# A change to a kernel

A Trainium2 kernel in raw Bass. Each change is traced through the code before it is run; then its result is given, and at the end why.

## The inputs

From the reference program:

~~~python
D_MODEL = 1024
BATCH = 1
SEQ = 512
DEPTH = 2
DEC_BATCH = 8
DEC_SEQ = 16
PAST_LEN = 128
CHUNK = 64
EPS = 1e-6
BRANCHES = 4
A_HEADS = 8
A_KV_HEADS = 2
A_GROUP = A_HEADS // A_KV_HEADS
A_HEAD_DIM = 64
WINDOW = 128
A_WIN_CHUNKS = WINDOW // CHUNK
A_SCALE = A_HEAD_DIM ** -0.5
N_BUCKETS = 32
MAX_DISTANCE = 128
POOL_WINDOWS = (2, 4, 8, 16)
POOL_GROUPS = 4
POOL_GROUP_DIM = 128
POOL_WIDTH = POOL_GROUPS * POOL_GROUP_DIM
POOL_HIST = max(POOL_WINDOWS) - 1
C_HEADS = 8
C_Q_RANK = 256
C_KV_RANK = 128
C_NOPE_DIM = 64
C_ROPE_DIM = 32
C_V_DIM = 64
C_SCALE = (C_NOPE_DIM + C_ROPE_DIM) ** -0.5
ROPE_BASE = 10000.0
Q_BLOCK = 128
CONV_WIDTH = 512
CONV_K = 31
D_FF = -(-8 * D_MODEL // (3 * 256)) * 256
IN_SIZES = (A_HEADS * A_HEAD_DIM, A_KV_HEADS * A_HEAD_DIM, A_KV_HEADS * A_HEAD_DIM, POOL_WIDTH,
            C_Q_RANK, C_KV_RANK, C_ROPE_DIM, 2 * CONV_WIDTH, BRANCHES * D_MODEL)
IN_COLS = sum(IN_SIZES)
kernel_name = 'hybrid_streaming_encoder_step'
~~~

The reference program's inputs, by name, type and shape:

~~~text
x_prompt: float32 [1, 512, 1024]
x_sample: float32 [8, 16, 1024]
cache_mla_ckv: float32 [2, 8, 128, 128]
cache_mla_kpe: float32 [2, 8, 128, 32]
cache_swa_k: float32 [2, 8, 128, 2, 64]
cache_swa_v: float32 [2, 8, 128, 2, 64]
state_pool: float32 [2, 8, 15, 512]
state_conv: float32 [2, 8, 30, 512]
norm_mix: float32 [2, 1024]
norm_ffn: float32 [2, 1024]
norm_final: float32 [1024]
w_in: float32 [2, 1024, 6816]
swa_sinks: float32 [2, 8]
rel_bias: float32 [32, 8]
w_o_a: float32 [2, 512, 1024]
w_pool: float32 [2, 4, 128, 128]
pool_scale: float32 [2, 512]
w_o_b: float32 [2, 512, 1024]
c_q_norm: float32 [2, 256]
w_uq: float32 [2, 256, 768]
c_kv_norm: float32 [2, 128]
w_uk: float32 [2, 128, 512]
w_uv: float32 [2, 128, 512]
w_o_c: float32 [2, 512, 1024]
conv_w: float32 [2, 31, 512]
conv_b: float32 [2, 512]
conv_ln_g: float32 [2, 512]
conv_ln_b: float32 [2, 512]
w_o_d: float32 [2, 512, 1024]
w_out: float32 [2, 1024, 1024]
w_ff_gate: float32 [2, 1024, 2816]
w_ff_up: float32 [2, 1024, 2816]
w_ff_down: float32 [2, 2816, 1024]
~~~

## The kernel

This version passes the check below. Parts that the changes do not touch are left out, as marked.

~~~python
import math
from contextlib import ExitStack
import concourse.bass as bass
import numpy as np
from concourse import mybir
F32 = mybir.dt.float32
F32R = mybir.dt.float32r
ACT = mybir.ActivationFunctionType
ALU = mybir.AluOpType
AX = mybir.AxisListType
P = 128
L = 2
DM = 1024
KT = DM // P
NP = 512
NB, NQ = 8, 16
NS = NB * NQ
T = NP + NS
HALF = T // 2
PT1 = NP - HALF
PAST = 128
SK = PAST + NQ
EPS = 1e-6
CHUNK = 64
NH, NKV, GRP, HD = 8, 2, 4, 64
A_SCALE = HD ** -0.5
C_SCALE = (64 + 32) ** -0.5
SKEYS = 64 + NQ
TAPS = 31
CH, PH = TAPS - 1, 15
NBUCKET = 32
RELW = 192
# ... lines 33 to 37 left out
BIG = float(2.0 ** 100)
# ... lines 39 to 42 left out
CB = 4 * NH + NB
# ... lines 44 to 85 left out
    for name, bank in u:
# ... lines 87 to 90 left out
BANK, N_BANK_USES, BANK_TOTAL = _bank_uses()
FF_CHUNKS = (8, 8, 6)
# ... lines 93 to 96 left out
        self.load, self.part, self.cols, self.summed, self.count = load, part, cols, summed, count
# ... lines 98 to 100 left out
    def add(load, part, cols, summed=None):
# ... lines 102 to 118 left out
        first = plain
# ... lines 120 to 136 left out
        for _ in range(KT):
            unit(n)
    return ops, loads, quads, units, plain, sums
FF_OPS, FF_LOADS, FF_QUADS, FF_UNITS, N_PLAIN, N_SUMS = _ff_operands()
# ... lines 141 to 144 left out
    def __init__(self, sem, per_layer, credit=0):
        self.sem, self.per, self.credit = sem, per_layer, credit
    def at(self, layer, k):
        return layer * self.per + (k + self.credit)
def encoder(nc, io):
    ctx = ExitStack()
    with ctx:
        base = -(-nc.sbuf_base // 64) * 64
        def sb(name, shape, dt, offset):
            size = -(-int(np.prod(shape[1:])) * 4 // 32) * 32
            assert base + offset + size <= nc.sbuf_usable_end, (name, offset + size)
            return nc.alloc_sbuf_tensor_at(name, shape, dt, offset=base + offset), offset + size
        at = 0
        h_hi, at = sb("h_hi", [P, KT, T], F32R, at)
        h_lo, at = sb("h_lo", [P, KT, T], F32R, at)
# ... lines 160 to 164 left out
        for s in range(2):
            w_hi[s], at = sb(f"w_hi{s}", [P, UW], F32R, at)
            w_lo[s], at = sb(f"w_lo{s}", [P, UW], F32R, at)
            if s == 0:
                raw[2], _ = sb("w_raw2", [P, UW], F32, at - 2 * UW * 4)
                raw[3], _ = sb("w_raw3", [P, UW], F32, at - UW * 4)
            else:
                t_sum[F_SUM3], _ = sb("w_sum3", [P, HW], F32, at - 2 * UW * 4)
                t_sum[F_SUM2], _ = sb("w_sum2", [P, HW], F32, at - 2 * UW * 4 + HW * 4)
                t_sum[F_SUM4], _ = sb("w_sum4", [P, HW], F32, at - UW * 4)
        x, at = sb("x", [P, KT, T], F32, at)
        ident, at = sb("ident", [P, P], F32, at)
# ... lines 177 to 183 stand in the diff
        gfin, at = sb("gain_final", [P, KT], F32, at)
        pinv, at = sb("pool_first", [P, 4, 16], F32, at)
        eps, at = sb("eps", [P, 1], F32, at)
        sg, at = sb("gate", [P, T], F32, at)
        t2a, at = sb("prod0", [P, T], F32, at)
        t2b, at = sb("prod1", [P, T], F32, at)
        t2 = [t2a, t2b]
        sq_at = at
        sq0, at = sb("square0", [P, T], F32, at)
        sq1, at = sb("square1", [P, T], F32, at)
        sq = [sq0, sq1]
        rstd, at = sb("rstd", [P, T], F32, at)
        ff_at = at
        wuq, at = sb("w_uq", [P, 2, NH * P], F32, at)
        wuk, at = sb("w_uk", [P, NH, P], F32, at)
        wuv, at = sb("w_uv", [P, NH * 64], F32, at)
        wpl_at = at
        wpl, at = sb("w_pool", [P, 4, P], F32, at)
        kTs_at = at
        kTs, at = sb("k_sample", [P, NB, SKEYS], F32, at)
        Vs_at = at
# ... lines 205 to 212 stand in the diff
        cvp, oe = sb("conv_prompt", [P, 4, CH + NP], F32, o)
        cvs, oe = sb("conv_sample", [P, 4, NB, CH + NQ], F32, oe)
        pool_at = oe
# ... lines 216 to 222 stand in the diff
        kper_at = o
# ... lines 224 to 237 stand in the diff
        kh, qh = [None] * 2, [None] * 2
# ... lines 239 to 248 stand in the diff
        assert o <= q_at
        oTs, _ = sb("o_latent_sample", [P, NH, NS], F32, cq_at)
# ... lines 251 to 253 left out
        S, PT = [sq0, sq1], [t2b, rstd]
# ... lines 255 to 279 left out
        late, _ = sb("act_late", [P, 4, HALF], F32, sq_at)
# ... lines 281 to 283 left out
        relb, _ = sb("rel_bias_sb", [NBUCKET, NH], F32, R)
        hot, _ = sb("bucket_hot", [NBUCKET, RELW], F32, R + 64)
        relv, _ = sb("rel_values", [NH, RELW], F32, R + 64 + RELW * 4)
        G = [ctx.enter_context(nc.psum_tensor(f"gemm{s}", [P, 2, 512], F32)) for s in range(2)]
        QX, QV, QY, QW = G[0][:, 0, 0:HALF], G[0][:, 1, 0:HALF], G[1][:, 0, 0:HALF], G[1][:, 1, 0:HALF]
        B = {b: ctx.enter_context(nc.psum_tensor(f"side{b}", [P, 512], F32)) for b in range(4, 8)}
        QZ = B[6][:, 0:HALF]
        def sem(name):
            return ctx.enter_context(nc.semaphore(name))
        def signal(name, per, credit=0):
            return Signal(sem(name), per, credit)
# ... lines 295 to 301 left out
        passed = {e: sem(f"waits_passed_{e}") for e in ("pool", "pe", "dve")}
        w_loaded = [signal(f"w_loaded{s}", UNITS // 2 * 16) for s in range(2)]
        w_high = signal("w_high", 2 * UNITS)
        w_split = signal("w_split", 2 * UNITS, 4)
# ... lines 306 to 312 stand in the diff
        sq_used = signal("sq_used", 4)
# ... lines 314 to 320 left out
        wts_loaded = signal("small_weights_loaded", 64)
# ... lines 322 to 329 left out
        pooled = signal("pooled", 4)
# ... lines 331 to 343 stand in the diff
        a_exp = signal("a_exp", 10)
# ... lines 345 to 351 stand in the diff
        o_split = signal("o_split", 16)
# ... lines 353 to 382 left out
        def window_out(t):
            return qT[:, 0:4 * NP].rearrange("p (n t q) -> p n t q", t=4, q=64)[:, :, t, :]
        def window_out_s(t):
            return oc[:, t * NS:(t + 1) * NS]
# ... lines 387 to 389 left out
            return (2 + 2 * j, 3 + 2 * j) if j < 4 else (6 + j,)
# ... lines 391 to 396 stand in the diff
            return slice(0, CUT * P), slice(CUT * P, width)
        def f_slot(t):
            return (f_hi01[:, t, :], f_lo01[:, t, :]) if t < 2 else (hu_hi[:, t - 2, :], hu_lo[:, t - 2, :])
        def ff_operand(n):
            op = FF_OPS[n]
            if op.summed in (None, F_SUM1):
                src = raw[op.load % 4][:, op.part * HW:op.part * HW + op.cols]
# ... lines 404 to 413 left out
        def evacuated(eng, l, name):
            _, bank, k = BANK[name]
# ... lines 416 to 419 left out
        def _(eng):
# ... lines 421 to 426 left out
            for l in range(L):
                def one(name):
                    return layer_of(io[name], l)
                eng.wait_ge(h_ready.sem, h_ready.at(l, 0))
                eng.wait_ge(outs.sem, outs.at(l, 0))
                eng.dma_start(vec[:, :], one("vec")).then_inc(vec_loaded.sem, 16)
# ... lines 433 to 437 left out
                    unit(s, s, layer_of(io["ws_in"], l * A_UNITS + s), UW)
# ... lines 439 to 445 stand in the diff
                        unit(i * 2 + s, s, layer_of(io["ws_in"], l * A_UNITS + i * 2 + s), UW)
                eng.dma_start(kTs[:, :, 0:64], one("k_full")[:, :, 64:128]).then_inc(cache_loaded.sem, 16)
                eng.dma_start(Vs[0:64, :, :], one("v_tok")).then_inc(cache_loaded.sem, 16)
                eng.dma_start(ccT[:, :, :], one("ckv_t")).then_inc(cache_loaded.sem, 16)
                eng.dma_start(cct[:, :, :], one("ckv_tok")).then_inc(cache_loaded.sem, 16)
                eng.dma_start(kpc[:, :, :], one("kpe_t")).then_inc(cache_loaded.sem, 16)
# ... lines 452 to 457 left out
                eng.dma_start(wukt[:, :], one("w_ukt")).then_inc(wukt_loaded.sem, 16)
# ... lines 459 to 463 left out
                for r, (width, _, _) in enumerate(FF_LOADS):
# ... lines 465 to 468 left out
                    else:
                        _, plain, sums = FF_LOADS[r - 4]
# ... lines 471 to 481 left out
        def _(eng):
# ... lines 483 to 508 left out
        def _(eng):
# ... lines 510 to 543 left out
            for l in range(L):
# ... lines 545 to 570 left out
                def colsum(name, tiles, waits, square=None):
                    for n, tile in enumerate(tiles):
                        waits(n)
                        for hf, cols in halves:
                            if n == 0:
                                fill(l, (name, hf))
                            mm = eng.matmul(B[4 + hf][:, 0:HALF], ones[:, :], tile[:, cols],
# ... lines 578 to 588 left out
                for g in range(4):
                    eng.wait_ge(pooled.sem, pooled.at(l, g + 1))
                    if g == 0:
                        eng.wait_ge(wts_loaded.sem, wts_loaded.at(l, 64))
                    for hf, cols in halves:
                        bank = fill(l, ("pool", g, hf))
                        eng.matmul(bank[:, 0:HALF], wpl[:, g, :], pld[:, cols], start=True, stop=True)\
                           .then_inc(side.sem, 1)
# ... lines 597 to 604 left out
                for hf, cols in halves:
                    bank = fill(l, ("kpe", hf))
                    eng.matmul(bank[:, 0:HALF], dup[:, :], kper[:, cols], start=True, stop=True)\
                       .then_inc(side.sem, 1)
# ... lines 609 to 618 stand in the diff
                new_rows(0)
                for n in (1, 2, 3, 0, 4, 5, 6, 7):
# ... lines 621 to 623 left out
                    mm = eng.transpose(bank[0:w, (n % 4) * P:(n % 4 + 1) * P],
                                       vT[:, 64 * (n + 1) - w:64 * (n + 1)], ident[:, :])
                    if n in (0, 7):
                        mm.then_inc(side.sem, 1)
                new_rows(1)
                def a_scores(j):
# ... lines 630 to 650 stand in the diff
                    mm.then_inc(side.sem, 1)
                def a_turn(j):
# ... lines 653 to 655 left out
                    if j == 0:
                        eng.sem_inc(passed["pe"], 1)
                    for c in range(4):
                        mm = eng.transpose(bank[0:w, c * P:(c + 1) * P], S[j % 2][:, c * w:(c + 1) * w], ident[:, :])
                    mm.then_inc(side.sem, 1)
                def a_values(j):
# ... lines 662 to 664 left out
                    if j == 0:
                        eng.sem_inc(passed["pe"], 1)
                    for kv in range(2):
                        part = slice(64 * kv, 64 * kv + 64)
                        if j < 8:
                            mm = eng.matmul(bank[part, 0:256], vwin[j // 4][0:w, j % 4, part],
                                            PT[j % 2][0:w, 256 * kv:256 * kv + 256], start=True, stop=True)
                        else:
                            for c in range(4):
                                mm = eng.matmul(bank[part, 64 * c:64 * c + 64], Vs[:, 4 * (j - 8) + c, part],
# ... lines 675 to 680 stand in the diff
                    evacuated(eng, l, name)
                eng.wait_ge(cache_loaded.sem, cache_loaded.at(l, 80))
                a_scores(0)
                for j in range(10):
                    if j + 1 == 8:
                        evacuated(eng, l, ("new", 0))
# ... lines 687 to 699 left out
                def queries(h, hf):
                    bank = fill(l, ("Cq", h, hf))
                    for k in range(2):
                        mm = eng.matmul(bank[:, 0:HALF], wuq[:, k, h * P:(h + 1) * P], cq[:, k, halves[hf][1]],
                                        start=(k == 0), stop=(k == 1))
                    mm.then_inc(side.sem, 1)
                def keys(h):
# ... lines 707 to 717 stand in the diff
                    eng.matmul(bank[:, :], ckvT[:, t * P:(t + 1) * P], wuv[:, :], start=True, stop=True)\
                       .then_inc(side.sem, 1)
# ... lines 720 to 726 left out
                values_out(3)
# ... lines 728 to 734 stand in the diff
                    tile = 4 if h == 0 else 0
                    def merge_step():
                        nonlocal tile
                        n = next(spread)
                        merge_tiles(2 * KT + h, tile, tile + n)
# ... lines 740 to 747 stand in the diff
                        bank = fill(l, ("Ct", h, i))
# ... lines 749 to 755 stand in the diff
                            fill(l, ("Cv", h))
                            if h == 0:
# ... lines 758 to 764 stand in the diff
                    evacuated(eng, l, ("Ck", h))
                    if h == 1:
                        eng.wait_ge(kh_rope.sem, kh_rope.at(l, 2))
# ... lines 768 to 797 left out
                    values(3).then_inc(side.sem, 1)
                    merge_step()
                evacuated(eng, l, ("Cl", NH - 1))
                def s_scores(b):
                    bank = fill(l, ("Ss", b))
                    new = slice(NP + NQ * b, NP + NQ * (b + 1))
# ... lines 804 to 818 stand in the diff
                    if b + 1 < NB:
                        s_scores(b + 1)
                    merge_tiles(3 * KT, b, b + 1)
# ... lines 822 to 828 stand in the diff
                evacuated(eng, l, ("Sv", NB - 2))
                evacuated(eng, l, ("Sv", NB - 1))
                bank = fill(l, "Su")
                for h in range(NH):
                    part = slice(64 * (h % 2), 64 * (h % 2) + 64)
                    mm = eng.matmul(bank[part, (h // 2) * P:(h // 2 + 1) * P], wuv[:, 64 * h:64 * h + 64],
                                    oTs[:, h, :], start=True, stop=True)
                mm.then_inc(side.sem, 1)
# ... lines 837 to 852 left out
                def ff_unit(u, right, ready=None):
                    n, dst = FF_UNITS[u], G[u % 2]
                    psum(u % 2, FF_G0 + u // 2)
                    for part in range(2):
                        tiles, wh, wl = weights(n + part)
                        for k in range(tiles):
# ... lines 859 to 862 left out
                            for t, (w, r) in enumerate(((wh, hi), (wh, lo), (wl, hi))):
                                for hf, cols in halves:
                                    mm = eng.matmul(dst[:, hf, 0:HALF], w[:, cut], r[:, cols],
# ... lines 866 to 868 left out
                def block_product(n, dst, act, fresh):
                    _, wh, wl = weights(n)
                    for k in range(4):
                        cut = slice(k * P, (k + 1) * P)
                        for t, (w, r) in enumerate(((wh, ah), (wh, al), (wl, ah))):
                            mm = eng.matmul(dst, w[:, cut], r[act][:, k, :], start=fresh and k == 0 and t == 0,
# ... lines 875 to 910 left out
                for c, size in enumerate(FF_CHUNKS):
# ... lines 912 to 915 left out
                    first, pair = sum(FF_CHUNKS[0:c]), ff_pairs(c)[-1]
                    for m in range(KT):
# ... lines 918 to 923 left out
                        ff_unit(u, f_slot, (lambda k: eng.wait_ge(ff_ready.sem, ff_ready.at(l, first + k + 1)))
                                if m == 0 else None)
                        u += 1
            layer_norm_sum(L, 0)
        def filled(eng, l, name):
            eng.wait_ge(side.sem, side.at(l, BANK[name][0]))
# ... lines 930 to 937 stand in the diff
                eng.sem_inc(b_free[b].sem, 1)
            eng.sem_inc(outs.sem, 1)
# ... lines 940 to 969 left out
            for l in range(L):
# ... lines 971 to 993 left out
                for i in range(4):
                    g, free = take(2 * i)
# ... lines 996 to 999 left out
                for i in range(4):
                    g, free = take(8 + i)
# ... lines 1002 to 1014 left out
                def copy_unit(u, dst, rows=P):
                    g, free = take(u)
                    for hf, cols in halves:
                        eng.activation(dst[0:rows, cols], g[0:rows, hf, 0:HALF], ACT.Copy).then_inc(free, 1)
                eng.dma_start(io["x_park"], x[:, :, :]).then_inc(x_parked.sem, 16)
                copy_unit(12, ckvT)
                copy_unit(13, kper, 64)
# ... lines 1022 to 1029 stand in the diff
                    g, free = take(18 + t)
                    q = qT[:, 0:4 * NP].rearrange("p (n t q) -> p n t q", t=4, q=64)[:, :, t, :]
                    qs = qT[:, 4 * NP:4 * T].rearrange("p (b t q) -> p b t q", t=4, q=NQ)[:, :, t, :]
                    eng.activation(q[:, 0:HALF // 64, :], g[:, 0, 0:HALF].rearrange("p (n q) -> p n q", q=64),
                                   ACT.Copy).then_inc(free, 1)
                    eng.activation(q[:, HALF // 64:8, :], g[:, 1, 0:PT1].rearrange("p (n q) -> p n q", q=64), ACT.Copy)
# ... lines 1036 to 1042 stand in the diff
                eng.dma_start(out("o_k_s")[:, :, 0:PAST - NQ], out("k_full")[:, :, NQ:PAST]).then_inc(outs.sem, 16)
                eng.dma_start(out("o_v_s")[:, :, 0:PAST - NQ], out("v_full")[:, :, NQ:PAST]).then_inc(outs.sem, 16)
# ... lines 1045 to 1049 left out
                def branch_high(br, prompt, sample):
                    eng.wait_ge(unit_done.sem, unit_done.at(l, A_UNITS + 2 * KT * br))
                    for t in range(4):
                        eng.activation(as_part(br, o_hi[:, t, 0:NP]), prompt(t), ACT.Copy)
                        eng.activation(o_hi[:, t, NP:T], sample(t), ACT.Copy).then_inc(o_high.sem, 1)
# ... lines 1055 to 1077 left out
                eng.dma_start(out("o_ckv"), ckvT[:, :]).then_inc(outs.sem, 16)
                squares(l, 2, lambda k: cq[:, k, :], 5, lambda k: read_unit(eng, l, 14 + k))
                for t in range(4):
# ... lines 1081 to 1084 left out
                    eng.activation(o_hi[:, t, :], y[:, t, :], ACT.Copy).then_inc(o_high.sem, 1)
                stds(l, lambda hf: ("cqn", hf), 2 * P)
# ... lines 1087 to 1101 stand in the diff
                eng.activation(vwin[0][:, 1:4, :].rearrange("p t c -> p (t c)"), bank[:, P:4 * P], ACT.Copy)\
                   .then_inc(freed(("vwin", 0)), 1)
                bank = filled(eng, l, ("vwin", 1))
                eng.activation(vwin[1][:, :, :].rearrange("p t c -> p (t c)"), bank[:, :], ACT.Copy)\
                   .then_inc(freed(("vwin", 1)), 1)
                new_rows(1)
                def a_exps(j):
                    w = 4 * awidth(j)
                    eng.wait_ge(a_shift.sem, a_shift.at(l, j + 1))
                    eng.activation(S[j % 2][:, 0:w], S[j % 2][:, 0:w], ACT.Exp).then_inc(a_exp.sem, 1)
# ... lines 1112 to 1114 left out
                for j in range(10):
# ... lines 1116 to 1123 left out
                    eng.activation(PT[j % 2][0:w, 0:512], bank[0:w, :], ACT.Copy).then_inc(freed(("At", j)), 1)
                    bank = filled(eng, l, ("Av", j))
                    if j < 8:
                        eng.activation(qT[:, 256 * j:256 * j + 256], bank[:, 0:256], ACT.Copy)\
# ... lines 1128 to 1134 stand in the diff
                    if len(n) > 1:
                        merge_gate(n[1])
# ... lines 1137 to 1139 left out
                for t in range(4):
                    bank = filled(eng, l, ("V", t))
                    eng.activation(v_tok[t][:, :], bank[:, :], ACT.Copy).then_inc(freed(("V", t)), 1)
                eng.wait_ge(o_split.sem, o_split.at(l, 12))
                def c_exp(n, name, w):
                    eng.wait_ge(c_nmax.sem, c_nmax.at(l, n + 1))
                    bank = filled(eng, l, name)
                    eng.activation(S[n % 2][:, 0:w], bank[:, 0:w], ACT.Exp, bias=stat(n, 16, 1), scale=C_SCALE,
                                   accum_out=stat(n, 17, 1)).then_inc(freed(name), 1)
# ... lines 1149 to 1156 left out
                for h in range(NH):
# ... lines 1158 to 1173 left out
                    part = slice(64 * (h % 2), 64 * (h % 2) + 64)
                    bank = filled(eng, l, ("Cv", h))
                    eng.activation(cout[part, h // 2, 0:NP], bank[part, :], ACT.Copy).then_inc(freed(("Cv", h)), 1)
                def s_out(b):
                    bank = filled(eng, l, ("Sv", b))
                    eng.activation(oTs[:, :, NQ * b:NQ * b + NQ], heads(bank[:, 0:P]), ACT.Copy)\
                       .then_inc(freed(("Sv", b)), 1)
                c_exp(4 * NH, ("Ss", 0), SK)
                for b in range(NB):
# ... lines 1183 to 1190 stand in the diff
                bank = filled(eng, l, "Su")
                eng.activation(cout[:, :, NP:T], bank[:, :].rearrange("p (t q) -> p t q", t=4), ACT.Copy)\
                   .then_inc(freed("Su"), 1)
# ... lines 1194 to 1210 left out
                def cast(n):
# ... lines 1212 to 1219 left out
                    src, hi, _ = ff_operand(n)
# ... lines 1221 to 1330 left out
        def _(eng):
# ... lines 1332 to 1359 left out
            for l in range(L):
                eng.wait_ge(vec_loaded.sem, vec_loaded.at(l, 16))
                scaled(l, 0, lambda hf: ("norm", 0, hf))
                for k in range(KT):
# ... lines 1364 to 1366 left out
                    eng.scalar_tensor_tensor(t2[k % 2][:, :], x[:, k, :], gain, rstd[:, :], ALU.mult, ALU.mult)\
# ... lines 1368 to 1371 left out
                eng.wait_ge(rel_parked, 16 * 4)
# ... lines 1373 to 1378 stand in the diff
                    if i == 0:
                        eng.wait_ge(hist_loaded.sem, hist_loaded.at(l, 32))
                    g = G[1]
                    eng.tensor_tensor(cvp[:, i, CH:CH + HALF], sg[:, 0:HALF], g[:, 0, 0:HALF], ALU.mult)\
                       .then_inc(g_free[1].sem, 1)
                    eng.tensor_tensor(cvp[:, i, CH + HALF:CH + NP], sg[:, HALF:NP], g[:, 1, 0:PT1], ALU.mult)
                    eng.tensor_tensor(cvs[:, i, :, CH:CH + NQ], heads(sg[:, NP:T]), heads(g[:, 1, PT1:HALF]), ALU.mult)\
                       .then_inc(g_free[1].sem, 1)
                def refill(l, name):
                    _, bank, k = BANK[name]
                    eng.wait_ge(b_free[bank].sem, b_free[bank].at(l, k))
                def conv(first, last):
                    for n in range(first, last):
# ... lines 1392 to 1415 left out
                        ins = eng.scalar_tensor_tensor(dst, src, w, acc, ALU.mult, ALU.add)
# ... lines 1417 to 1459 left out
                for t in range(4):
                    for hf, cols in halves:
                        bank = filled(eng, l, ("lnm", hf))
                        ins = eng.scalar_tensor_tensor(y[:, t, cols], bank[:, 0:HALF], -1.0 / (4 * P), y[:, t, cols],
# ... lines 1464 to 1482 left out
                def merge(n, m, first=False):
# ... lines 1484 to 1488 left out
                    if first:
                        for hf, cols in halves:
                            ins = eng.tensor_tensor(acc[:, cols], sg[:, cols], G[1][:, hf, 0:HALF], ALU.mult)
                            ins.then_inc(g_free[1].sem, 1)
                        eng.wait_ge(g_free[1].sem, g_free[1].at(l, n * 2 + (A_UNITS + 2)))
                        eng.sem_inc(merged.sem, 1)
# ... lines 1495 to 1505 left out
                for t in range(2):
                    eng.scalar_tensor_tensor(cq[:, t, :], cq[:, t, :], vec[:, V_CQN + t:V_CQN + t + 1], rstd[:, :],
                                             ALU.mult, ALU.mult).then_inc(cq_ready.sem, 1)
                eng.wait_ge(x_parked.sem, x_parked.at(l, 16))
# ... lines 1510 to 1518 stand in the diff
                    bank = filled(eng, l, ("As", j))[:, 0:4 * w].rearrange("p (c k) -> p c k", c=4)
                    s = S[j % 2][:, 0:4 * w].rearrange("p (c k) -> p c k", c=4)
# ... lines 1521 to 1528 left out
                    eng.scalar_tensor_tensor(s, bank, scale, bias, ALU.mult, ALU.add).then_inc(freed(("As", j)), 1)
# ... lines 1530 to 1541 left out
                def a_back(j):
# ... lines 1543 to 1553 left out
                    eng.tensor_tensor(s, s, dn.unsqueeze(2).to_broadcast([P, 4, w]), ALU.mult).then_inc(a_norm.sem, 1)
                eng.wait_ge(bias_loaded.sem, bias_loaded.at(l, 16 * (2 + NH)))
                a_front(0)
                for j in range(10):
# ... lines 1558 to 1560 left out
                    for n in a_merges(j):
                        if n == KT:
                            branch_low(BRANCH_B, pool_out, pool_out_s)
                        merge(n, n % KT, first=n < KT)
                branch_low(BRANCH_A, window_out, window_out_s)
                eng.wait_ge(o_split.sem, o_split.at(l, 12))
                for s in range(2):
# ... lines 1568 to 1573 stand in the diff
                def c_back(n, name, w):
                    evacuated(eng, l, name)
                    eng.reciprocal(stat(n, 18, 1), stat(n, 17, 1)).then_inc(c_step.sem, 1)
                    eng.wait_ge(c_step.sem, c_step.at(l, c_order[("b", n)]))
                    eng.tensor_scalar(S[n % 2][:, 0:w], S[n % 2][:, 0:w], stat(n, 18, 1), None, ALU.mult)\
# ... lines 1579 to 1588 stand in the diff
                    if b + 1 < NB:
                        seq.append(("f", 4 * NH + b + 1))
                    seq.append(("b", 4 * NH + b))
                c_order = {name: k + 1 for k, name in enumerate(seq)}
                def queries(h, hf):
                    bank = filled(eng, l, ("Cq", h, hf))
                    if hf == 0:
                        eng.tensor_tensor(qh[h % 2][:, 0:HALF], bank[:, 0:HALF], cs[:, 0:HALF], ALU.mult)\
# ... lines 1597 to 1604 stand in the diff
                for h in range(NH):
# ... lines 1606 to 1819 left out
def lay_out(d):
    c = np.ascontiguousarray
    cat = np.concatenate
# ... lines 1823 to 1830 left out
    qa, ka, va, ub, cq, ckv, kpe, ud, gate = (w[:, :, a:b] for a, b in (
        (0, 512), (512, 640), (640, 768), (768, 1280), (1280, 1536), (1536, 1664), (1664, 1696), (1696, 2720),
        (2720, 6816)))
# ... lines 1834 to 1867 left out
    def kv(a):
# ... lines 1869 to 1871 left out
    kpt = d["cache_mla_kpe"].transpose(0, 3, 1, 2)
    cnt = np.minimum(2 ** (np.arange(4) + 1)[:, None], np.arange(16)[None, :] + 1).astype(np.float32)
    out = {
        "x": xs.reshape(T, KT, P).transpose(2, 1, 0),
        "ws_in": np.stack(u, 1).reshape(L * A_UNITS, P, UW),
        "ws_gate": cat([tiles(gate[:, :, DM * g:DM * g + DM]) for g in order], 1).reshape(L * M_PAIRS, P, UW),
        "ws_proj": cat([tiles(p) for p in proj], 1).reshape(L * M_PAIRS, P, 4 * P),
        "ws_out": tiles(d["w_out"]).reshape(L * KT, P, UW),
# ... lines 1880 to 1886 stand in the diff
        "vec": vec,
        "g_final": d["norm_final"].reshape(KT, P).T,
        "k_full": kv(d["cache_swa_k"]), "v_full": kv(d["cache_swa_v"]),
# ... lines 1890 to 1901 stand in the diff
    return {k: c(v) for k, v in out.items()}
def kernel(**inputs):
# ... lines 1904 to 1906 left out
    arrays = lay_out({k: np.asarray(v) for k, v in inputs.items()})
# ... lines 1908 to 1919 left out
    ckv, kpe = r["o_ckv"].swapaxes(1, 2), r["o_kpe"].swapaxes(1, 2)
# ... lines 1921 to 1927 left out
~~~

## The check

Each version is built for the chip and then run in the instruction-level simulator with its race detector on. The run must end, and the outputs must be finite and agree with the reference within bounds. A version can fail by a data race, a semaphore race, a deadlock, NaN or inf, wrong values, a read of memory that it has not written, or a refusal by the build. The simulator fills memory that was never written with NaN and refuses most reads of bytes that still belong to an earlier tile.

## Change 1, to the kernel above

~~~diff
--- before.py
+++ after.py
@@ -177,7 +177,7 @@
         ones, at = sb("ones", [P, P], F32, at)
         dup, at = sb("dup", [64, P], F32, at)
         cs, at = sb("cos_sin", [P, T], F32, at)
-        qh1_at = at
+        bias_p_at = at
         bias_p, at = sb("bias_prompt", [P, 4, P], F32, at)
         bias_s, at = sb("bias_sample", [P, SKEYS], F32, at)
         vec, at = sb("vec", [P, NVEC], F32, at)
@@ -205,8 +205,8 @@
         Vs, at = sb("v_sample", [SKEYS, NB, P], F32, at)
         ccT, at = sb("ckv_cache_t", [P, NB, PAST], F32, at)
         cct, at = sb("ckv_cache_tok", [P, NB, P], F32, at)
-        kpc, at = sb("kpe_cache", [64, NB, PAST], F32, at)
-        ntk, at = sb("ckv_new_tok", [NQ, NB, P], F32, at)
+        kpc, at = sb("kpe_cache", [P, NB, PAST], F32, at)
+        ntk, at = sb("ckv_new_tok", [P, NB, P], F32, at)
         R = at
         o = R
         y, o = sb("conv_out", [P, 4, T], F32, o)
@@ -216,7 +216,7 @@
         pbp, oe = sb("pool_prompt", [P, 4, PH + NP], F32, oe)
         pbs, q_at = sb("pool_sample", [P, 4, NB, PH + NQ], F32, oe)
         qT, o = sb("q_window", [P, 4 * T], F32, q_at)
-        kT, o = sb("k_window", [P, NP], F32, o)
+        kT, o = sb("k_window", [P, 2, NP], F32, o)
         v_at = o
         vT, o = sb("v_window", [P, T], F32, o)
         ckvT, o = sb("ckv", [P, T], F32, o)
@@ -224,14 +224,12 @@
         kper, o = sb("kpe_raw", [64, T], F32, o)
         cq_at = o
         cq, o = sb("cq", [P, 2, T], F32, o)
-        v_tok = [sb("v_tok_0", [P, NH * 64], F32, o)[0], sb("v_tok_1", [P, NH * 64], F32, Vs_at)[0],
+        v_tok = [sb("v_tok_0", [P, NH * 64], F32, bias_p_at)[0], sb("v_tok_1", [P, NH * 64], F32, Vs_at)[0],
                  sb("v_tok_2", [P, NH * 64], F32, Vs_at + NP * 4)[0], sb("v_tok_3", [P, NH * 64], F32, kTs_at)[0]]
         o_lo, o = sb("o_lo", [P, 4, T], F32R, R)
         o_hi, o = sb("o_hi", [P, 4, T], F32R, o)
-        kpeT, o = sb("kpe", [64, T], F32, o)
+        kpeT, o = sb("kpe", [P, T], F32, o)
         small, o = sb("softmax_stats", [P, 64], F32, o)
-        mask_q, o = sb("mask_queries", [1, P], F32, o)
-        mask_k, o = sb("mask_keys", [1, CHUNK], F32, o)
         assert o <= pool_at
         vwin = [sb("v_tok0", [P, 4, P], F32, kper_at)[0], sb("v_tok1", [P, 4, P], F32, wpl_at)[0]]
         oc, _ = sb("o_window_sample", [P, 512], F32, v_at)
@@ -239,10 +237,9 @@
         kh[0], o = sb("k_head0", [P, NP], F32, q_at)
         kh[1], o = sb("k_head1", [P, NP], F32, o)
         qh[0], o = sb("q_head0", [P, NP], F32, o)
-        qh[1], _ = sb("q_head1", [P, NP], F32, qh1_at)
-        qns, o = sb("q_nope_sample", [P, NS], F32, o)
+        qh[1], o = sb("q_head1", [P, NP], F32, o)
         qls, o = sb("q_latent_sample", [P, NB, NH, NQ], F32, o)
-        qps, o = sb("q_rope_sample", [64, NB, NH, NQ], F32, o)
+        qps, o = sb("q_sample", [P, NB, NH, NQ], F32, o)
         assert o <= v_at + T * 4
         cout, o = sb("o_latent_heads", [P, 4, T], F32, pool_at)
         wukt, o = sb("w_uk_t", [P, NH * 64], F32, o)
@@ -306,7 +303,6 @@
         part_done = signal("part_done", UNITS, 2)
         unit_done = signal("unit_done", UNITS, 2)
         g_free = [signal(f"gemm_read{s}", 2 * USES, 1) for s in range(2)]
-        pe_step = signal("pe_row_tile", 8)
         side = signal("side_filled", N_BANK_USES)
         b_free = {b: signal(f"side_read{b}", BANK_TOTAL[b], 1) for b in range(4, 8)}
         sq_ready = signal("sq_ready", 23, KT)
@@ -331,13 +327,13 @@
         ckv_ready = signal("ckv_ready", 1)
         cq_ready = signal("cq_ready", 2)
         kpe_rot = signal("kpe_rotated", 1)
-        masks = signal("mask_rows", 1)
+        pads = signal("pads_zeroed", 3)
         wukt_loaded = signal("w_uk_t_loaded", 16)
         kh_rope = signal("keys_rope_rows", 2)
         x_parked = signal("x_parked", 16)
         x_back = [signal(f"x_back{s}", 16) for s in range(2)]
         hist_out = signal("histories_out", 16 * 4)
-        kv_out = signal("keys_values_out", 16 * 4)
+        kv_out = signal("keys_values_out", 16 * 5)
         outs = signal("outs", 16 * 4, 1)
         a_shift = signal("a_shifted", 10)
         a_sinkd = signal("a_sink_diff", 10)
@@ -345,7 +341,7 @@
         a_esink = signal("a_exp_sink", 10)
         a_step = signal("a_step", 50)
         a_norm = signal("a_probs", 10)
-        c_step = signal("c_step", 2 * CB)
+        c_step = signal("c_step", 2 * CB + 4 * NH)
         c_nmax = signal("c_negmax", CB)
         c_norm = signal("c_probs", CB)
         o_high = signal("o_high", 16)
@@ -391,6 +387,8 @@
         def layer_of(ap, i):
             dims = " ".join("abcdef"[:len(ap.shape) - 2])
             return ap[bass.ds(i, 1)].rearrange(f"z y {dims} -> (z y) {dims}")
+        def heads(ap):
+            return ap.rearrange("p (h q) -> p h q", q=NQ)
         def whole(t):
             return t[(slice(None),) * len(t.shape)]
         def parts(width):
@@ -439,7 +437,7 @@
                 eng.wait_ge(op_done.sem, op_done.at(l, 0))
                 eng.dma_start(wpl[:, :, :], one("w_pool")).then_inc(wts_loaded.sem, 16)
                 eng.dma_start(wuq[:, :, :], one("w_uq")).then_inc(wts_loaded.sem, 16)
-                eng.dma_start(wuk[64:128, :, :], one("w_uk")).then_inc(wts_loaded.sem, 16)
+                eng.dma_start(wuk[:, :, :], one("w_uk")).then_inc(wts_loaded.sem, 16)
                 eng.dma_start(wuv[:, :], one("w_uv")).then_inc(wts_loaded.sem, 16)
                 with eng.Fori(1, A_UNITS // 2) as i:
                     for s in range(2):
@@ -609,10 +607,11 @@
                 eng.wait_ge(ckv_ready.sem, ckv_ready.at(l, 1))
                 def new_rows(half):
                     bank = fill(l, ("new", half))
+                    tokens = [slice(NP + NQ * b, NP + NQ * b + NQ) for b in range(4 * half, 4 * half + 4)]
                     for n in range(4):
-                        tokens = slice(NP + NQ * (4 * half + n), NP + NQ * (4 * half + n) + NQ)
-                        eng.transpose(bank[0:NQ, n * P:(n + 1) * P], ckvT[:, tokens], ident[:, :])
-                        mm = eng.matmul(bank[64:SKEYS, n * P:(n + 1) * P], vT[:, tokens], ident[:, :],
+                        eng.transpose(bank[0:NQ, n * P:(n + 1) * P], ckvT[:, tokens[n]], ident[:, :])
+                    for n in range(4):
+                        mm = eng.matmul(bank[64:SKEYS, n * P:(n + 1) * P], vT[:, tokens[n]], ident[:, :],
                                         start=True, stop=True)
                     mm.then_inc(side.sem, 1)
                 read_unit(eng, l, 17)
@@ -630,21 +629,16 @@
                     bank, w = fill(l, ("As", j)), awidth(j)
                     if j >= 8:
                         eng.sem_inc(passed["pe"], 1)
-                    for c in range(4):
-                        for kv in range(2):
-                            part = slice(64 * kv, 64 * kv + 64)
-                            if j < 8:
-                                if c // 2 != kv:
-                                    continue
-                                if c == 2:
-                                    mm.then_inc(pe_step.sem, 1)
-                                    eng.wait_ge(pe_step.sem, pe_step.at(l, j + 1))
-                                    eng.sem_inc(passed["pe"], 1)
-                                mm = eng.matmul(bank[:, c * w:(c + 1) * w],
-                                                qT[part, 256 * j + P * (c % 2):256 * j + P * (c % 2) + P],
-                                                kT[part, 64 * (j + 1) - w:64 * (j + 1)], start=True, stop=True)
-                            else:
-                                b = 4 * (j - 8) + c
+                    if j < 8:
+                        out = bank[:, 0:4 * w].rearrange("p (v c k) -> p v c k", v=2, c=2)
+                        for c in range(2):
+                            mm = eng.matmul(out[:, :, c, :], qT[:, 256 * j + P * c:256 * j + P * c + P],
+                                            kT[:, :, 64 * (j + 1) - w:64 * (j + 1)], start=True, stop=True)
+                    else:
+                        for c in range(4):
+                            b = 4 * (j - 8) + c
+                            for kv in range(2):
+                                part = slice(64 * kv, 64 * kv + 64)
                                 mm = eng.matmul(bank[part, c * w:(c + 1) * w],
                                                 qT[part, 4 * NP + 64 * b:4 * NP + 64 * b + 64],
                                                 kTs[part, b, :], start=True, stop=True)
@@ -675,6 +669,7 @@
                                                 PT[j % 2][0:w, P * c + 64 * kv:P * c + 64 * kv + 64],
                                                 start=True, stop=True)
                     mm.then_inc(side.sem, 1)
+                eng.wait_ge(pads.sem, pads.at(l, 3))
                 read_unit(eng, l, 20)
                 read_unit(eng, l, 21)
                 for name in (("vwin", 0), ("vwin", 1)):
@@ -707,11 +702,12 @@
                     bank = fill(l, ("Ck", h))
                     if h == 0:
                         eng.wait_ge(wukt_loaded.sem, wukt_loaded.at(l, 16))
-                    eng.matmul(bank[64:128, :], wukt[:, 64 * h:64 * h + 64], ckvT[:, 0:NP], start=True, stop=True)\
+                    rows, first = (bank[64:128, :], 0) if h == 0 else (bank[:, :], 64 * h - 64)
+                    eng.matmul(rows, wukt[:, first:64 * h + 64], ckvT[:, 0:NP], start=True, stop=True)\
                        .then_inc(side.sem, 1)
                 def sample_queries(h):
                     bank = fill(l, ("Cl", h))
-                    eng.matmul(bank[:, 0:NS], wuk[64:128, h, :], qns[64:128, :], start=True, stop=True)\
+                    eng.matmul(heads(bank[:, 0:NS]), wuk[:, h, :], qps[:, :, h, :], start=True, stop=True)\
                        .then_inc(side.sem, 1)
                 def values_out(t):
                     bank = fill(l, ("V", t))
@@ -728,7 +724,6 @@
                 keys(0)
                 merge_tiles(2 * KT, 3, 4)
                 sample_queries(0)
-                eng.wait_ge(masks.sem, masks.at(l, 1))
                 eng.wait_ge(kh_rope.sem, kh_rope.at(l, 1))
                 for h in range(NH):
                     spread = iter((1, 0, 1, 1, 0, 1, 1, 0, 1, 0, 1, 1) if h == 0 else (1,) * 12)
@@ -740,8 +735,7 @@
                         tile += n
                     def scores(i):
                         bank, w = fill(l, ("Cs", h, i)), P * (i + 1)
-                        eng.matmul(bank[:, 0:w], qh[h % 2][:, P * i:w], kh[h % 2][:, 0:w], start=True, stop=False)
-                        eng.matmul(bank[:, w - CHUNK:w], mask_q[:, :], mask_k[:, :], start=False, stop=True)\
+                        eng.matmul(bank[:, 0:w], qh[h % 2][:, P * i:w], kh[h % 2][:, 0:w], start=True, stop=True)\
                            .then_inc(side.sem, 1)
                     def turn(i):
                         eng.wait_ge(c_norm.sem, c_norm.at(l, 4 * h + i + 1))
@@ -749,7 +743,7 @@
                         for k in range(i + 1):
                             mm = eng.transpose(bank[:, k * P:(k + 1) * P], S[i % 2][:, k * P:(k + 1) * P], ident[:, :])
                         mm.then_inc(side.sem, 1)
-                    part = slice(64 * (h % 2), 64 * (h % 2) + 64)
+                    two = slice(P * (h // 2), P * (h // 2) + P)
                     def values(i):
                         evacuated(eng, l, ("Ct", h, i))
                         if i == 0:
@@ -758,7 +752,7 @@
                                 for t in range(4):
                                     evacuated(eng, l, ("V", t))
                         for k in range(i + 1):
-                            mm = eng.matmul(B[6][part, i * P:(i + 1) * P], v_tok[k][:, 64 * h:64 * h + 64],
+                            mm = eng.matmul(B[6][:, i * P:(i + 1) * P], v_tok[k][:, two],
                                             PT[i % 2][:, k * P:(k + 1) * P], start=(k == 0), stop=(k == i))
                         return mm
                     ahead = h + 1 < NH
@@ -804,15 +798,15 @@
                     ql = qls[:, b, :, :].rearrange("p h q -> p (h q)")
                     qp = qps[:, b, :, :].rearrange("p h q -> p (h q)")
                     eng.matmul(bank[:, 0:PAST], ql, ccT[:, b, :], start=True, stop=False)
+                    eng.matmul(bank[:, PAST:PAST + NQ], ql, ckvT[:, new], start=True, stop=False)
                     eng.matmul(bank[:, 0:PAST], qp, kpc[:, b, :], start=False, stop=True)
-                    eng.matmul(bank[:, PAST:PAST + NQ], ql, ckvT[:, new], start=True, stop=False)
-                    eng.matmul(bank[:, PAST:PAST + NQ], qp, kpeT[0:64, new], start=False, stop=True)\
+                    eng.matmul(bank[:, PAST:PAST + NQ], qp, kpeT[:, new], start=False, stop=True)\
                        .then_inc(side.sem, 1)
                 def s_values(b):
                     evacuated(eng, l, ("St", b))
                     bank = fill(l, ("Sv", b))
                     eng.matmul(bank[:, 0:P], cct[:, b, :], PT[b % 2][:, 0:P], start=True, stop=False)
-                    eng.matmul(bank[:, 0:P], ntk[:, b, :], PT[b % 2][0:NQ, P:2 * P], start=False, stop=True)\
+                    eng.matmul(bank[:, 0:P], ntk[:, b, :], PT[b % 2][:, P:2 * P], start=False, stop=True)\
                        .then_inc(side.sem, 1)
                 s_scores(0)
                 for b in range(NB):
@@ -822,7 +816,7 @@
                     eng.wait_ge(c_norm.sem, c_norm.at(l, 4 * NH + b + 1))
                     bank = fill(l, ("St", b))
                     eng.transpose(bank[:, 0:P], S[b % 2][:, 0:PAST], ident[:, :])
-                    eng.transpose(bank[0:NQ, P:2 * P], S[b % 2][:, PAST:PAST + NQ], ident[:, :]).then_inc(side.sem, 1)
+                    eng.transpose(bank[:, P:2 * P], S[b % 2][:, P:2 * P], ident[:, :]).then_inc(side.sem, 1)
                     if b:
                         s_values(b - 1)
                 s_values(NB - 1)
@@ -930,8 +924,6 @@
             return B[BANK[name][1]]
         def freed(name):
             return b_free[BANK[name][1]].sem
-        def heads(ap):
-            return ap.rearrange("p (h q) -> p h q", q=NQ)
         @block.scalar
         def _(eng):
             for b in range(4, 8):
@@ -1022,8 +1014,10 @@
                 copy_unit(14, cq[:, 0, :])
                 copy_unit(15, cq[:, 1, :])
                 g, free = take(16)
-                eng.activation(kT[:, 0:HALF], g[:, 0, 0:HALF], ACT.Copy).then_inc(free, 1)
-                eng.activation(kT[:, HALF:NP], g[:, 1, 0:PT1], ACT.Copy)
+                for kv, part in enumerate((slice(0, 64), slice(64, 128))):
+                    ins = eng.activation(kT[part, kv, 0:HALF], g[part, 0, 0:HALF], ACT.Copy)
+                    eng.activation(kT[part, kv, HALF:NP], g[part, 1, 0:PT1], ACT.Copy)
+                ins.then_inc(free, 1)
                 eng.activation(kTs[:, :, 64:SKEYS], heads(g[:, 1, PT1:HALF]), ACT.Copy).then_inc(free, 1)
                 copy_unit(17, vT)
                 for t in range(4):
@@ -1036,7 +1030,8 @@
                     eng.activation(qs, heads(g[:, 1, PT1:HALF]), ACT.Copy).then_inc(free, 1)
                 read_unit(eng, l, 16)
                 read_unit(eng, l, 17)
-                eng.dma_start(out("o_k_p"), kT[:, NP - P:NP]).then_inc(kv_out.sem, 16)
+                for kv, part in enumerate((slice(0, 64), slice(64, 128))):
+                    eng.dma_start(out("o_k_p")[part, :], kT[part, kv, NP - P:NP]).then_inc(kv_out.sem, 16)
                 eng.dma_start(out("o_v_p"), vT[:, NP - P:NP]).then_inc(kv_out.sem, 16)
                 eng.dma_start(out("o_k_s")[:, :, PAST - NQ:PAST], kTs[:, :, 64:SKEYS]).then_inc(kv_out.sem, 16)
                 eng.dma_start(out("o_v_s")[:, :, PAST - NQ:PAST], heads(vT[:, NP:T])).then_inc(kv_out.sem, 16)
@@ -1087,15 +1082,16 @@
                 merge_gate(1)
                 for hf, cols in halves:
                     bank = filled(eng, l, ("kpe", hf))
-                    eng.activation(kpeT[0:64, cols], bank[0:64, 0:HALF], ACT.Copy).then_inc(freed(("kpe", hf)), 1)
+                    eng.activation(kpeT[:, cols], bank[:, 0:HALF], ACT.Copy).then_inc(freed(("kpe", hf)), 1)
                 evacuated(eng, l, ("kpe", 0))
                 evacuated(eng, l, ("kpe", 1))
                 eng.dma_start(out("o_kpe"), kpeT[0:32, :]).then_inc(outs.sem, 16)
                 def new_rows(half):
                     bank, some = filled(eng, l, ("new", half)), slice(4 * half, 4 * half + 4)
-                    eng.activation(ntk[:, some, :].rearrange("p b c -> p (b c)"), bank[0:NQ, :], ACT.Copy)
+                    eng.activation(ntk[0:NQ, some, :].rearrange("p b c -> p (b c)"), bank[0:NQ, :], ACT.Copy)
                     eng.activation(Vs[64:SKEYS, some, :].rearrange("p b c -> p (b c)"), bank[64:SKEYS, :], ACT.Copy)\
                        .then_inc(freed(("new", half)), 1)
+                eng.wait_ge(pads.sem, pads.at(l, 3))
                 new_rows(0)
                 bank = filled(eng, l, ("vwin", 0))
                 eng.activation(vwin[0][0:64, 0, :], bank[0:64, 0:P], ACT.Copy)
@@ -1128,7 +1124,7 @@
                            .then_inc(freed(("Av", j)), 1)
                     else:
                         if j == 8:
-                            eng.wait_ge(kv_out.sem, kv_out.at(l, 16 * 4))
+                            eng.wait_ge(kv_out.sem, kv_out.at(l, 16 * 5))
                         eng.activation(oc[:, :].rearrange("p (t b q) -> p b t q", t=4, q=NQ)[:, 4 * (j - 8):4 * (j - 7)],
                                        bank[:, 0:256].rearrange("p (b t q) -> p b t q", b=4, t=4),
                                        ACT.Copy).then_inc(freed(("Av", j)), 1)
@@ -1183,8 +1179,7 @@
                     if b + 1 < NB:
                         c_exp(4 * NH + b + 1, ("Ss", b + 1), SK)
                     bank = filled(eng, l, ("St", b))
-                    eng.activation(PT[b % 2][:, 0:P], bank[:, 0:P], ACT.Copy)
-                    eng.activation(PT[b % 2][0:NQ, P:2 * P], bank[0:NQ, P:2 * P], ACT.Copy).then_inc(freed(("St", b)), 1)
+                    eng.activation(PT[b % 2][:, 0:2 * P], bank[:, 0:2 * P], ACT.Copy).then_inc(freed(("St", b)), 1)
                     if b:
                         s_out(b - 1)
                 s_out(NB - 1)
@@ -1373,6 +1368,9 @@
                 eng.wait_ge(loaded, 16 * 5)
                 eng.memset(cvp[:, :, 0:CH], 0.0).then_inc(hist_zeroed.sem, 1)
                 eng.memset(pbp[:, :, 0:PH], 0.0).then_inc(hist_zeroed.sem, 1)
+                eng.memset(ntk[:, :, :], 0.0).then_inc(pads.sem, 1)
+                eng.memset(kT[64:128, 0, :], 0.0).then_inc(pads.sem, 1)
+                eng.memset(kT[0:64, 1, :], 0.0).then_inc(pads.sem, 1)
                 def glu(i):
                     eng.wait_ge(unit_done.sem, unit_done.at(l, 2 * i + 2))
                     read_unit(eng, l, 2 * i)
@@ -1510,9 +1508,6 @@
                 merge(0, 0, first=True)
                 read_unit(eng, l, 13)
                 eng.tensor_tensor(kper[:, :], kper[:, :], cs[0:64, :], ALU.mult).then_inc(kpe_rot.sem, 1)
-                eng.memset(mask_k[:, :], -BIG)
-                eng.memset(mask_q[:, CHUNK:P], 0.0)
-                eng.memset(mask_q[:, 0:CHUNK], 1.0).then_inc(masks.sem, 1)
                 merge(1, 1, first=True)
                 def a_front(j):
                     w = awidth(j)
@@ -1568,6 +1563,9 @@
                     eng.tensor_copy(kh[s][0:64, :], kpeT[:, 0:NP]).then_inc(kh_rope.sem, 1)
                 def c_front(n, name, w):
                     bank = filled(eng, l, name)
+                    if n < 4 * NH:
+                        eng.memset(bank[0:CHUNK, w - CHUNK:w], -BIG).then_inc(c_step.sem, 1)
+                        eng.wait_ge(c_step.sem, c_step.at(l, c_order[("m", n)]))
                     eng.tensor_reduce(stat(n, 16, 1), bank[:, 0:w], AX.X, ALU.max, negate=True).then_inc(c_step.sem, 1)
                     eng.wait_ge(c_step.sem, c_step.at(l, c_order[("f", n)]))
                     eng.tensor_scalar(stat(n, 16, 1), stat(n, 16, 1), C_SCALE, None, ALU.mult).then_inc(c_nmax.sem, 1)
@@ -1579,10 +1577,10 @@
                        .then_inc(c_norm.sem, 1)
                 seq = []
                 for h in range(NH):
-                    seq.append(("f", 4 * h))
+                    seq += [("m", 4 * h), ("f", 4 * h)]
                     for i in range(4):
                         if i + 1 < 4:
-                            seq.append(("f", 4 * h + i + 1))
+                            seq += [("m", 4 * h + i + 1), ("f", 4 * h + i + 1)]
                         seq.append(("b", 4 * h + i))
                 seq.append(("f", 4 * NH))
                 for b in range(NB):
@@ -1597,8 +1595,7 @@
                            .then_inc(freed(("Cq", h, 0)), 1)
                         return
                     eng.tensor_tensor(qh[h % 2][:, HALF:NP], bank[:, 0:PT1], cs[:, HALF:NP], ALU.mult)
-                    eng.tensor_copy(qns[64:128, :], bank[64:128, PT1:HALF])
-                    eng.tensor_tensor(qps[:, :, h, :], heads(bank[0:64, PT1:HALF]), heads(cs[0:64, NP:T]), ALU.mult)\
+                    eng.tensor_tensor(qps[:, :, h, :], heads(bank[:, PT1:HALF]), heads(cs[:, NP:T]), ALU.mult)\
                        .then_inc(freed(("Cq", h, 1)), 1)
                 queries(0, 0)
                 queries(0, 1)
@@ -1880,7 +1877,7 @@
         "ws_ff": np.stack(ff[0:FF_STREAM], 1).reshape(L * FF_STREAM, P, UW),
         "ws_fd": np.stack(ff[FF_STREAM:], 1).reshape(L * KT, P, FF_CHUNKS[-1] * P),
         "w_uq": fm(uq),
-        "w_uk": d["w_uk"].reshape(L, P, NH, 64).transpose(0, 3, 2, 1),
+        "w_uk": cat([np.zeros((L, 64, NH, P), np.float32), d["w_uk"].reshape(L, P, NH, 64).transpose(0, 3, 2, 1)], 1),
         "w_ukt": d["w_uk"].reshape(L, P, NH * 64),
         "w_uv": d["w_uv"],
         "w_pool": d["w_pool"].transpose(0, 2, 1, 3),
@@ -1890,12 +1887,12 @@
         "v_tok": d["cache_swa_v"].reshape(L, NB, PAST, P)[:, :, 64:].transpose(0, 2, 1, 3),
         "ckv_t": d["cache_mla_ckv"].transpose(0, 3, 1, 2),
         "ckv_tok": d["cache_mla_ckv"].transpose(0, 2, 1, 3),
-        "kpe_t": cat([kpt, kpt], 1),
+        "kpe_t": cat([kpt, kpt, np.zeros_like(kpt), np.zeros_like(kpt)], 1),
         "conv_hist": room(d["state_conv"].reshape(L, NB, CH, 4, P).transpose(0, 4, 3, 1, 2)),
         "pool_hist": room(d["state_pool"].reshape(L, NB, PH, 4, P).transpose(0, 4, 3, 1, 2)),
         "rel_bias": d["rel_bias"],
         "ident": np.eye(P, dtype=np.float32), "ones": np.ones((P, P), np.float32),
-        "dup": np.tile(np.eye(32, dtype=np.float32), (2, 4)),
+        "dup": cat([np.tile(np.eye(32, dtype=np.float32), (2, 2)), np.zeros((64, 64), np.float32)], 1),
         "cs": rotary(), "hot": buckets(),
         "pinv": np.broadcast_to((np.float32(1) / cnt)[None], (P, 4, 16)),
     }
~~~

### Trace

1. The hunks in order.
- `bias_p_at` renames `qh1_at`.
- `kpc` and `ntk` grow to 128 partitions.
- `kT` becomes `[P, 2, NP]`.
- `v_tok_0` moves onto `bias_prompt`. `kpeT` takes 128 rows and the mask rows go.
- `qh[1]` moves into the `q_at` chain, `qns` goes, `qps` takes 128 rows.
- `pe_step` goes, and `masks` becomes `pads` (3). `kv_out` is 16*5 and `c_step` is `2 * CB + 4 * NH`.
- `heads` moves up, and `wuk` is loaded whole.
- PE: `new_rows` is split into two loops, and `a_scores` uses two matmuls for j < 8. A `pads` wait is added. `keys`, `sample_queries`, `scores`, `values`, `s_scores`, `s_values` and the `St` transpose change.
- ACT: the `kT` halves, the `o_k_p` DMAs, `kpeT`, `ntk`, the `kv_out` wait and the `PT` copy.
- DVE: three pad memsets, the mask memset in PSUM, `seq`, and the `qps` product.
- Host: `w_uk`, `kpe_t` and `dup` are padded with zeros.

2. Does the `q_at` chain fit? `qT` is 10240 B, `kT` 4096 B and `vT` 2560 B, so `v_at + T*4` is q_at + 16896. Four head buffers take 8192, `qls` 4096 and `qps` 4096, giving 16384. The assert holds. The other chain gains 2048 B in `kT` and loses 2048 B in `v_tok_0`, so its printed end is unchanged.

3. `qps` now spans q_at + 12288 to 16384 and covers part of `kT` and all of `oc` (at 14336). Can DVE write it while `oc` or `kT` is still read? DVE runs `branch_low(BRANCH_A, window_out, window_out_s)` and then `eng.wait_ge(o_split.sem, o_split.at(l, 12))` before any query. ACT drains the output DMAs with `kv_out.at(l, 16 * 5)` at j == 8, before it writes `oc`. The DMAs on `kv_out` are two for `o_k_p` and one each for `o_v_p`, `o_k_s` and `o_v_s`: five, matching the constant.

4. `v_tok_0` is 512 * 4 = 2048 B, exactly `bias_prompt`. Does ACT overwrite a bias still in use? The window loop has `a_exps` wait on `a_shift.at(l, j + 1)`, and the last of these comes after every DVE bias read. The `V` copies come after that loop. The next layer's bias load is in left-out lines, so its order against the last `v_tok[0]` read cannot be checked.

5. Pads. DVE zeroes `ntk`, `kT[64:128, 0, :]` and `kT[0:64, 1, :]`, each incrementing `pads` by 1, so the total is 3 per layer. PE waits for `pads.at(l, 3)` before the scores, and ACT waits before writing `ntk[0:NQ]`. ACT's `kT` writes are `kT[part, kv, ...]` with (0:64, 0) and (64:128, 1), disjoint from the zeroed halves. Every byte of `kT` therefore has a writer.

6. `a_scores`, j < 8. The view places (v, c, k) at (2v + c)*w + k. The stationary operand is `qT[:, 256*j + P*c ...]`, and the zeros in `kT[:, v, :]` remove the other kv head. For c = 0 this fills chunks 0 and 2, and for c = 1 chunks 1 and 3, the same values as the removed row-tile code. The second start=True clears written-bits, but nothing accumulates later in that bank, so data stays. Both matmuls use all rows, so no row-tile pair needs `pe_step`. The removed block also incremented `passed["pe"]` eight times; no printed line waits on that semaphore, and any waiter would be in left-out lines.

7. `new_rows` writes rows 0:16 by transposes and rows 64:80 by single matmuls. These are different quadrants, with no accumulation.

8. `keys(h)`: for h = 1 the columns are 0:128, and the upper 64 output rows come from columns 64:128, which is head 1. For h = 7 they are 384:512. Head 0 keeps its half. `values` uses `two`: for h = 3 that is 128:256, and rows 64:128 are head 3. ACT reads `bank[part, :]`, which is that half. The groups i = 0..3 in `B[6]` run one after another, each finished before the next start, so their bits do not matter afterwards.

9. Mask. The fill is followed by `memset(bank[0:CHUNK, w - CHUNK:w], -BIG)`, a 4-byte PSUM write by VectorE, which is legal. It then increments and waits on `c_step` before the reduce. Counts: 32 for m, 40 for f and 40 for b give 112, and `2 * 40 + 32` = 112. The order m, f, m, f, b matches front 0, front 1, back 0. ACT reads the bank only after `c_nmax`, so there is no bank collision. Adding -2^100 to a small score gives -2^100 anyway.

10. Padded operands in the sample path. `kpe_t` is 4*32 = 128 rows with the last 64 zero. `dup` has columns 64:128 zero, so `kpeT` rows 64:128 are zero. `w_uk` has rows 0:64 zero. `qps[:, :, h, :]` is [128, 8, 16] and the output `heads(bank[:, 0:NS])` has the same shape. Rows 64:128 are multiplied by `cs`, as they already are for `qh`, whose no-rope rows must come through unrotated; the fill inside `rotary()` is not printed.

11. The `St` transpose reads S columns 128:256, while the sample exp writes up to 144. Are 144:256 unwritten? Heads before it wrote `S` up to width 512, so they hold finite stale values. `PT` rows 16:128 of that block meet the zero rows of `ntk`, and the product is zero.

12. `s_scores(b)`, all in one bank from `fill(l, ("Ss", b))`, now issues in this order:
 - (i) `bank[:, 0:PAST]`, ql, start=True.
 - (ii) `bank[:, PAST:PAST + NQ]`, ql, start=True.
 - (iii) `bank[:, 0:PAST]`, qp, start=False.
 - (iv) `bank[:, PAST:PAST + NQ]`, qp, start=False.
 Does (ii) disturb the group opened by (i)? The Trainium skill's page on PSUM states that the first-matmul flag clears the written-bits of the whole 2 KiB bank on each quadrant written, and that a later matmul without it overwrites where the bit is clear. Both outputs cover 128 partitions, so (ii) clears the bits of columns 0:128 in all four quadrants and sets only 128:144. Then (iii) finds columns 0:128 clear and overwrites: the latent product ql·ccT is lost. (iv) finds 128:144 set and adds correctly. The old order closed (i)+(iii) before (ii), which was safe.

13. Trips: b = 0, b = 4 and b = 7 all issue the same four instructions, so every sample stream loses the latent part of its scores over 128 cached keys, while the 16 new keys keep theirs. The softmax stays finite, since both parts are finite. The wrong probabilities go through `PT`, `Sv`, `oTs` and `Su` into `cout[:, :, NP:T]` and so into the sample outputs, in both layers. PE completes matmuls in program order, so no schedule avoids this. That page adds that the chip raises no error here.

14. Weighing. The certain fault is step 12: finite attention scores missing their main term for all cached keys. The unseen bias reload and any unseen waiter on `passed["pe"]` are only possibilities. No NaN source or unwritten read turned up, and the counts agree. The forecast is a run that ends with finite outputs differing from the reference on the sample tokens.

Verdict before the run: it gives wrong values (chance of passing: 4 in 100).

### Result

The version was refused by the build.

~~~text
AssertionError: tensor_copy partition size mismatch: AP[0] has 64 partitions, AP[1] has 128 partitions
  line 1910, in kernel: encoder(nc, io)
  line 1325, in encoder: @block.vector
  line 1563, in _: eng.tensor_copy(kh[s][0:64, :], kpeT[:, 0:NP]).then_inc(kh_rope.sem, 1)
~~~

## Trying a fix

The message names the copy at line 1563: its output `kh[s][0:64, :]` (AP[0]) has 64 partitions, its input `kpeT[:, 0:NP]` (AP[1]) has 128. The change declares `kpeT` as `[P, T]` in place of `[64, T]`, so the unchanged full slice doubled. A repair has to supply the 64 rope rows and leave rows 64:128 of `kh`, the keys without rope, alone; slicing the input does that and keeps the padded `kpeT` for `s_scores`. The other printed uses of the grown tiles name their rows or want all 128. The build stopped before the fault of step 12 could show: in `s_scores` the second start=True clears the written-bits of columns 0:128 before the `kpc` product adds there. Closing the first group before the second opens cures that, so those two lines return to their old order.

~~~diff
--- before.py
+++ after.py
@@ -799,6 +799,6 @@
                     qp = qps[:, b, :, :].rearrange("p h q -> p (h q)")
                     eng.matmul(bank[:, 0:PAST], ql, ccT[:, b, :], start=True, stop=False)
+                    eng.matmul(bank[:, 0:PAST], qp, kpc[:, b, :], start=False, stop=True)
                     eng.matmul(bank[:, PAST:PAST + NQ], ql, ckvT[:, new], start=True, stop=False)
-                    eng.matmul(bank[:, 0:PAST], qp, kpc[:, b, :], start=False, stop=True)
                     eng.matmul(bank[:, PAST:PAST + NQ], qp, kpeT[:, new], start=False, stop=True)\
                        .then_inc(side.sem, 1)
@@ -1561,5 +1561,5 @@
                 eng.wait_ge(o_split.sem, o_split.at(l, 12))
                 for s in range(2):
-                    eng.tensor_copy(kh[s][0:64, :], kpeT[:, 0:NP]).then_inc(kh_rope.sem, 1)
+                    eng.tensor_copy(kh[s][0:64, :], kpeT[0:64, 0:NP]).then_inc(kh_rope.sem, 1)
                 def c_front(n, name, w):
                     bank = filled(eng, l, name)
~~~

Both sides of the copy now have 64 partitions, and each accumulation group in `s_scores` ends before the next clears the bank's bits. No count, wait or address changes. What remains is what the refusal hid: the early memsets of `ntk` and `kT` against last-layer readers, and the bias reload against `v_tok_0`, all resting partly on left-out lines. Those weigh less than the two faults mended, so a pass is the likelier result. Chance of passing: 77 in 100.

The patched version passed the check.

The pass confirms that with both hunks the version builds and its outputs agree with the reference; it was not run on a chip. The patch cures the fault for the check and keeps the padded `kpeT`. It gives up only the new order of two matmuls in `s_scores`, adding no wait. The two hunks were tested together. The message bears out the need for the slice of `kpeT`; the need for the first hunk, the order in `s_scores`, is not proven by a run of its own.

## Why change 1 failed

The builder requires both operands of `tensor_copy` to have the same partition count; that rule comes from the message, and it is applied while the kernel is traced. Before the change the bare slice was legal because the buffer had only the rows that the destination names. For `s_scores` the rule is on the Trainium skill's page on PSUM: a first matmul clears the written-bits of its whole bank on the quadrants that it writes, so the next matmul of a group still open there overwrites the partial sum.

On a chip. The build refuses this version, so no program exists and nothing reaches a chip.

The trace in hindsight. No step visited the copy. Step 1 recorded that "`kpeT` takes 128 rows", and step 10 worked out the contents of rows 64:128, but neither listed the readers of `kpeT`. The copy is printed as context just above `c_front` in the diff; comparing its `0:64` destination with the new declaration shows the mismatch.

Step 12 named another fault, and by the PSUM page its reasoning holds. No run showed its wrong values: the build refused the failing version, and the patched version closes the first group before it opens the second. By the PSUM page, step 13 describes what a built program would compute on a chip. Step 14 and the verdict erred in expecting a completed run, since the build stops first.

Step 11 said the heads wrote `S` "up to width 512". That holds only for `S[1]`; `S[0]` serves i = 0 and 2 and reaches 384. Both cover 144:256, so its conclusion stands.

To carry over. When a buffer's partition count is widened, list every unchanged use that slices it with a bare `:` on the partition dimension, and compare that count with the other operand of each instruction. Do this before judging values, since the build's shape checks come first.
